# A change to a kernel

A Trainium2 kernel in raw Bass. Each change is traced through the code before it is run; then its result is given, and at the end why.

## The inputs

From the reference program:

~~~python
D_MODEL = 1024
BATCH = 1
SEQ = 512
DEPTH = 1
EPS = 1e-6
D_MIX = D_MODEL
GLA_HEADS = 4
GLA_DK = 64
GLA_DV = 128
GLA_WIDTH = GLA_HEADS * GLA_DV
GLA_QK_WIDTH = GLA_HEADS * GLA_DK
GLA_GATE_RANK = 16
GLA_GATE_NORMALIZER = 16.0
GLA_CHUNK = 64
SSD_HEADS = 8
SSD_HEAD_DIM = 64
SSD_WIDTH = SSD_HEADS * SSD_HEAD_DIM
SSD_GROUPS = 2
SSD_STATE = 64
SSD_CONV = 4
SSD_CHUNK = 128
SSD_BC_WIDTH = SSD_GROUPS * SSD_STATE
SSD_CONV_DIM = SSD_WIDTH + 2 * SSD_BC_WIDTH
IN_SIZES = (GLA_QK_WIDTH, GLA_QK_WIDTH, GLA_WIDTH, GLA_GATE_RANK, GLA_WIDTH,
            SSD_WIDTH, SSD_CONV_DIM, SSD_HEADS)
IN_TOTAL = (2 * GLA_QK_WIDTH + 2 * GLA_WIDTH + GLA_GATE_RANK
            + SSD_WIDTH + SSD_CONV_DIM + SSD_HEADS)
PEER_HEADS = 8
PEER_KEYS = 128
PEER_EXPERTS = PEER_KEYS * PEER_KEYS
PEER_TOPK = 16
PEER_DQ = 256
PEER_HALF = PEER_DQ // 2
PEER_BLOCK = 128
DEPTH_2 = 2
CHUNK = 64
N_A_LAYERS = DEPTH_2 // 2
N_B_LAYERS = DEPTH_2 - N_A_LAYERS
GMLP_BLOCK = 128
LN_EPS = 1e-5
def setup_inputs(seed=0):
    out = dict(first_inputs(seed))
    for name, value in second_inputs(seed + 1).items():
        if name != "x":
            out[name + "_2"] = value
    return out
def setup_inputs(seed=0):
    import zlib
    import numpy as np
    out = dict(_drawn_inputs(seed))
    spreads = {}
    factors = {'gla_norm_w': 3.313,
     'a_ln_b_2': 6.16,
     'ssd_conv_b': 3.333,
     'ssd_norm_w': 4.134,
     'norm_ffn_w': 3.382}
    for name, (base, spread) in spreads.items():
        noise = np.random.default_rng([zlib.crc32(name.encode()), seed]).standard_normal(out[name].shape)
        drawn = base * np.exp(spread * noise) if base else spread * noise
        out[name] = jnp.asarray(drawn.astype(out[name].dtype))
    for name, factor in factors.items():
        out[name] = (out[name] * factor).astype(out[name].dtype)
    return out
~~~

## The kernel

This version passes the check below. Parts that the changes do not touch are left out, as marked.

~~~python
import numpy as np
import concourse.bass as bass
from concourse import mybir
from contextlib import ExitStack
F32 = mybir.dt.float32
F32R = mybir.dt.float32r
I32 = mybir.dt.int32
U32 = mybir.dt.uint32
ALU = mybir.AluOpType
ACT = mybir.ActivationFunctionType
AX = mybir.AxisListType
T = 512
WR = 4
SP = 64
ND = T - SP
EPS = 1e-6
LN_EPS = 1e-5
NEG = -3.0e38
COLS = {}
_n = 0
for _name, _k in (("mix", 8), ("ffn", 8), ("fin", 8), ("g2", 64), ("kv", 8), ("glab", 2), ("glan", 1),
                  ("cw", 24), ("cb", 6), ("dskip", 4), ("ssdn", 4), ("dtb", 1), ("alog", 1)):
    COLS[_name] = _n
    _n += _k
NVEC = _n
class Lane:
    def __init__(self, sem):
        self.sem, self.count, self.items = sem, 0, []
    def put(self, fns, after, sem=None, by=1):
        if sem is None:
            self.count += 1
            token = (self.sem, self.count)
        else:
            token = None
        self.items.append((fns, after, sem or self.sem, by))
        return token
    def emit(self, eng):
        seen = {}
        for fns, after, sem, by in self.items:
            for s, v in after:
                if seen.get(s.name, 0) < v:
                    seen[s.name] = v
                    eng.wait_ge(s, v)
            for fn in fns[:-1]:
                fn(eng)
            last = fns[-1]
            if last is not None:
                last(eng).then_inc(sem, by)
class Ring:
    def __init__(self, bufs):
        self.bufs, self.free, self.at = bufs, [[] for _ in bufs], 0
    def take(self):
        i = self.at % len(self.bufs)
        self.at += 1
        return i, self.bufs[i], list(self.free[i])
    def release(self, i, *tokens):
        self.free[i] = list(tokens)
def build_program(nc, A, out):
    ctx = ExitStack()
    def sb(name, shape, dt=F32, scope=None):
        return (scope or ctx).enter_context(nc.sbuf_tensor(name, shape, dt))
    def sem(name):
        return ctx.enter_context(nc.semaphore(name))
    pe_l, act_l, dve_l, pool_l, sp_l = (Lane(sem(n)) for n in ("s_pe", "s_act", "s_dve", "s_pool", "s_sp"))
    def pe(fns, *after):
        return pe_l.put(fns if isinstance(fns, list) else [fns], after)
    def act(fn, *after):
        return act_l.put([fn], after)
    def dve(fn, *after):
        return dve_l.put([fn], after)
    after_part = []
    def pool(fn, *after):
        t = pool_l.put([fn], (*after, *after_part))
        after_part.clear()
        return t
    def pool_part(fn, *after):
        t = pool(fn, *after, (pool_l.sem, pool_l.count))
        after_part.append(t)
        return t
    dma_counts = {}
    def dma(dst, src, s, *after, lane=None):
        (lane or sp_l).put([lambda e: e.dma_start(dst, src)], after, sem=s, by=16)
        dma_counts[s.name] = dma_counts.get(s.name, 0) + 16
        return s, dma_counts[s.name]
    def lasts():
        return [(l.sem, l.count) for l in (pe_l, act_l, dve_l, pool_l) if l.count]
    gA = nc.dram_tensor("gA_scratch", (128, 128, ND), F32, kind="Internal").ap()
    gG = nc.dram_tensor("gG_scratch", (128, 128, ND), F32, kind="Internal").ap()
# ... lines 89 to 94 left out
    tmpb = sb("tmpb", [128, 4, T])
# ... lines 96 to 104 left out
    ps = [ctx.enter_context(nc.psum_tensor(f"ps{i}", [128, T], F32)) for i in range(8)]
    def col(name, i=0, lo=0, hi=128):
        c = COLS[name] + i
        return vec[lo:hi, c:c + 1]
    tmp = Ring([tmpb[:, i, :] for i in range(4)])
    sq = Ring([sqb[:, i, :] for i in range(2)])
    banks = Ring(ps)
    s_in = sem("s_in")
# ... lines 113 to 117 left out
    c_iota = pool(lambda e: e.iota(iota[:, :], [[1, 128]], base=0, channel_multiplier=0,
                                   allow_small_or_imprecise_dtypes=True))
    wsem = [sem(f"s_w{i}") for i in range(4)]
    tiles = []
# ... lines 122 to 129 left out
    def load_tile():
        n = state["dma"]
        if n < len(tiles):
            after = w_ready.get(n - 4, ())
            raw_ready[n] = dma(wraw[:, n % 4, :], tiles[n], wsem[n % 4], *after)
            state["dma"] += 1
    def split_tile():
        n = state["split"]
        if n >= len(tiles):
            return
        r, s = n % 4, n % WR
        free = w_used.get(n - WR, ())
        th = act(lambda e: e.activation(wh[:, s, :], wraw[:, r, :], ACT.Copy), raw_ready[n], *free)
        tl = pool(lambda e: e.tensor_tensor(wl[:, s, :], wraw[:, r, :], wh[:, s, :].bitcast(F32), ALU.subtract),
                  raw_ready[n], th, *free)
        w_ready[n] = (th, tl)
        state["split"] += 1
        load_tile()
    def next_tile():
        n = state["use"]
        state["use"] += 1
        return n, n % WR, w_ready[n]
    def tile_used(n, token):
        w_used[n] = (token,)
        split_tile()
# ... lines 155 to 161 left out
    def three(o, ah, al, bh, bl, start, stop):
        return [lambda e: e.matmul(o, ah, bh, start=start, stop=False),
                lambda e: e.matmul(o, ah, bl, start=False, stop=False),
                lambda e: e.matmul(o, al, bh, start=False, stop=stop)]
    def linear(m_tiles, ready, evac, tiles_each=1, xh=None, xl=None, kcs=8, side=None, between=None, first=1, ring=None,
               late=None, warm=False, t0=0):
        xh, xl, ring = xh or Xh, xl or Xl, ring or banks
        m, last, held = 0, None, []
        while m < m_tiles:
            group = first if m == 0 else 1
            if warm and m == m_tiles - 1:
                sqrt_next()
            bs = [ring.take() for _ in range(group)]
            for q in range(tiles_each):
                ws = [next_tile() for _ in range(group)]
                per = kcs // tiles_each
                for k in range(per):
                    kc = q * per + k
                    for (b, bank, free), (n, s, wtok) in zip(bs, ws):
                        last = pe(three(bank[:, t0:T], wh[:, s, k * 128:(k + 1) * 128],
                                        wl[:, s, k * 128:(k + 1) * 128], xh[:, kc, t0:T], xl[:, kc, t0:T],
                                        kc == 0, kc == kcs - 1),
                                  *wtok, *free, *ready[kc])
                        if k == per - 1:
                            tile_used(n, last)
                    if between is not None:
                        between()
            held += [(m + i, b, bank, last) for i, (b, bank, free) in enumerate(bs)]
            m += group
            if late is not None and m < 4:
                continue
            if late is not None:
                late()
                late = None
            for i, b, bank, tok in held:
                ring.release(b, *evac(i, bank, tok))
                if side is not None:
                    side(i)
            held = []
        return last
    def linear_tok(ntiles, ready, evac, late=None):
# ... lines 203 to 219 left out
        return last
    def split_x(c, src, tok, after, use_pool):
        th = act(lambda e: e.activation(Xh[:, c, :], src, ACT.Copy), tok, *after)
        eng = pool if use_pool else dve
        tl = eng(lambda e: e.tensor_tensor(Xl[:, c, :], src, Xh[:, c, :].bitcast(F32), ALU.subtract), th, tok, *after)
        return th, tl
# ... lines 226 to 228 left out
    def sum_add(st, src, *toks):
        if not st:
            t = act(lambda e: e.activation(sqacc[:, :], src, ACT.Square), *toks, *acc_free)
            st.append(t)
            return t
        j, buf, free = sq.take()
        ts = act(lambda e: e.activation(buf, src, ACT.Square), *toks, *free)
        t = dve(lambda e: e.tensor_tensor(sqacc[:, :], sqacc[:, :], buf, ALU.add), ts, st[-1])
        sq.release(j, t)
        st.append(t)
        return ts
    def sum_done(st, scale, fixed=False, tokens=False):
# ... lines 241 to 244 left out
        b, bank, free = banks.take()
        tm = pe(lambda e: e.matmul(bank[:, :], ones[:, :], sqacc[:, :], start=True, stop=True), st[-1], c_ones, *free)
        acc_free = [tm]
        tq = act(lambda e: e.activation(rs, bank[:, :], ACT.Sqrt, bias=epsc[:, 0:1], scale=scale), tm, c_eps, *used)
# ... lines 249 to 251 left out
        if tokens:
            b, bank2, free = banks.take()
            tm = pe([lambda e, c=c: e.matmul(bank2[:, c:c + 1], sqacc[:, c * 128:(c + 1) * 128], ones[:, 0:1],
                                             start=True, stop=True) for c in range(4)], st[-1], *free)
            acc_free = [tm]
            tq = act(lambda e: e.activation(rst4[:, i, :], bank2[:, 0:4], ACT.Sqrt, bias=epsc[:, 0:1], scale=scale),
# ... lines 258 to 265 left out
    def stage_norm(st, tokens=False):
        def late():
            _, norm_tok["t"], _, norm_tok["t4"] = sum_done(st, 1.0 / 1024, fixed=True, tokens=tokens)
        return late
    def sqrt_next():
        act(lambda e: e.activation(warmb[:, :], epsc[:, :], ACT.Sqrt), c_eps)
# ... lines 272 to 274 left out
    def fold(c, src, toks, w, i0, after):
        j, buf, free = tmp.take()
        t = dve(lambda e: e.tensor_scalar(buf, src[:, c, :], col(w, i0 + c), None, ALU.mult), d_vec, *toks, *free)
        r = split_x(c, buf, t, after, c > 0)
        tmp.release(j, *r)
        return r
    def norm_split(src, toks, w, i0, rs, tr, after):
        ready = []
        for c in range(8):
            j, buf, free = tmp.take()
            t = dve(lambda e, b=buf, c=c: e.scalar_tensor_tensor(out=b, in0=src[:, c, :], scalar=col(w, i0 + c),
                                                                 in1=rs, op0=ALU.mult, op1=ALU.mult),
                    tr, d_vec, *toks[c], *free)
            r = split_x(c, buf, t, after, c % 2 == 0)
            tmp.release(j, *r)
            ready.append(r)
        return ready
    def add_norm_fold(m, st, w, i0, htoks, after, w2=None, i2=0, tokens=False):
        rs, tr, _, _ = sum_done(st, 1.0 / 1024)
        new, ready = [], []
        for c in range(8):
            t = dve(lambda e, c=c: e.scalar_tensor_tensor(out=m[:, c, :], in0=m[:, c, :], scalar=col(w, i0 + c),
                                                          in1=rs, op0=ALU.mult, op1=ALU.mult), tr)
            eng = pool if w2 is None and c % 3 == 1 else dve
            t2 = eng(lambda e, c=c: e.tensor_tensor(hT[:, c, :], hT[:, c, :], m[:, c, :], ALU.add), t, *htoks[c])
            new.append((t2,))
            if w2 is not None:
                ready.append(fold(c, hT, new[c], w2, i2, after))
# ... lines 303 to 306 left out
        return new, ready, st
    for _ in range(2):
        load_tile()
    ready, st = [], []
    for c in range(8):
        ready.append(fold(c, hT, htoks[c], "mix", 0, []))
        if c % 2 == 0 and c < 4:
            split_tile()
    for _ in range(2):
        split_tile()
    for c in range(8):
        sum_add(st, hT[:, c, :], *htoks[c])
    s_c = sem("s_c")
    mixer = ExitStack()
    xs = sb("xs", [128, 6, T], scope=mixer)
    zs = sb("zs", [128, 4, T], scope=mixer)
    misc = sb("misc", [128, T], scope=mixer)
    gs = sb("gs", [128, 4, T], scope=mixer)
    acT_ = sb("acT", [8, T], scope=mixer)
    ea1 = sb("ea1", [8, 1], scope=mixer)
    tri = sb("tri", [128, 128], scope=mixer)
    p1 = pool(lambda e: e.memset(tri[:, :], 1.0))
    t_tri = pool(lambda e: e.affine_select(out=tri[:, :], in_=tri[:, :], compare_op=ALU.is_ge, fill=0.0, base=0,
                                           pattern=[[1, 128]], channel_multiplier=-1), p1)
    gla = ExitStack()
    xp = sb("xp", [128, 2, T + 4], scope=gla)
    cacc = sb("cacc", [128, 2, T], scope=gla)
    qT = sb("qT", [128, 2, T], scope=gla)
    kT = sb("kT", [128, 2, T], scope=gla)
    vt = sb("vt", [128, 4, T], scope=gla)
    w2 = sb("w2", [128, 256], scope=gla)
    d_w2 = dma(w2[32:48, :], A["w_gate2"], s_c)
    xpr = Ring([xp[:, i, :] for i in range(2)])
    car = Ring([cacc[:, i, :] for i in range(2)])
    t_xp0 = dve(lambda e: e.memset(xp[:, :, 0:4], 0.0))
    xs_tok, z_tok, q_tok, k_tok, g_tok, v_tok = {}, {}, {}, {}, {}, {}
    misc_tok = []
    def scaled(dst, bank, tok, *after):
        return dve(lambda e: e.tensor_tensor(dst, bank[:, :], RS, ALU.mult), tok, norm_tok["t"], *after)
    def silu(dst, bank, tok):
        j, buf, free = tmp.take()
        t = scaled(buf, bank, tok, *free)
        t2 = act(lambda e: e.activation(dst, buf, ACT.Silu), t)
        tmp.release(j, t2)
        return t2, t
    def evac_in(m, bank, tok):
        if m == 0:
            misc_tok.append(scaled(misc[:, :], bank, tok))
            return misc_tok
        if m < 3:
            q_tok[m - 1] = scaled(qT[:, m - 1, :], bank, tok)
            return [q_tok[m - 1]]
        k_tok[m - 3] = scaled(kT[:, m - 3, :], bank, tok)
        return [k_tok[m - 3]]
    def evac_rest(m, bank, tok):
        if m < 4:
            g_tok[m], t = silu(gs[:, m, :], bank, tok)
            return [t]
        if m < 10:
            c = m - 4
            i, buf, free = xpr.take()
            t = scaled(buf[:, 3:3 + T], bank, tok, t_xp0, *free)
            j, acc, free2 = car.take()
            t1 = dve(lambda e: e.tensor_scalar(acc, buf[:, 0:T], col("cw", c), None, ALU.mult), t, d_vec, *free2)
            for k in range(1, 4):
                t1 = dve(lambda e, k=k: e.scalar_tensor_tensor(out=acc, in0=buf[:, k:k + T],
                                                               scalar=col("cw", 6 * k + c), in1=acc,
                                                               op0=ALU.mult, op1=ALU.add), t1)
            xpr.release(i, t1)
            xs_tok[c] = act(lambda e: e.activation(xs[:, c, :], acc, ACT.Silu, bias=col("cb", c)), t1, d_vec)
            car.release(j, xs_tok[c])
            return [t]
        z_tok[m - 10], t = silu(zs[:, m - 10, :], bank, tok)
        return [t]
    linear(5, ready, evac_in, first=2, late=stage_norm(st, True))
    def evac_v(half, tc, bank, tok):
        v_tok[tc] = dve(lambda e: e.tensor_scalar(vt[:, tc, :], bank[:, :], RS4[:, tc:tc + 1], None, ALU.mult),
                        tok, norm_tok["t4"])
        return [v_tok[tc]]
    Gc = sb("Gc", [128, 2, T], scope=gla)
    eG = sb("eG", [128, 2, T], scope=gla)
    kin = sb("kin", [128, 2, T], scope=gla)
    kend = sb("kend", [128, 2, T], scope=gla)
    kendt = sb("kendt", [128, 4, 256], scope=gla)
    Sg = sb("Sg", [128, 2, 8, 128], scope=gla)
    gmask = sb("gmask", [128, 128], I32, scope=gla)
    gmf = kendt[:, 3, 0:128]
    m0 = pool(lambda e: e.memset(gmf, 1.0))
    m1 = pool(lambda e: e.affine_select(out=gmf, in_=gmf, compare_op=ALU.is_ge, fill=0.0, base=0,
                                        pattern=[[1, 128]], channel_multiplier=-1), m0)
    m2 = pool_part(lambda e: e.memset(kendt[0:64, 3, 64:128], 0.0), m1)
    t_gm = pool(lambda e: e.tensor_copy(gmask[:, :], gmf), m2)
    t_S0 = pool(lambda e: e.memset(Sg[:, :, 0, :], 0.0))
    qin_tok, kin_tok, kend_tok, dec_tok, kt_tok, s_tok, go_tok = {}, {}, {}, {}, {}, {}, {}
    y, acT = misc[0:8, :], acT_[:, :]
    z, lnz, u1 = cacc[0:8, 0, :], cacc[0:8, 1, :], kin[0:8, 0, :]
    scan_tok, ya, yb, fa, t1g = {}, {}, {}, {}, {}
    for m in range(2):
        b, bank, free = banks.take()
        t = pe(lambda e, m=m, bank=bank: e.matmul(bank[:, :], w2[32:48, m * 128:(m + 1) * 128], misc[32:48, :],
                                                  start=True, stop=True), d_w2, misc_tok[0], *free)
        ja, ya[m], fa = tmp.take()
        jb, yb[m], fb = tmp.take()
        t = act(lambda e, bank=bank, m=m: e.activation(ya[m], bank[:, :], ACT.Identity, bias=col("glab", m)),
                t, d_vec, *fa)
        banks.release(b, t)
        t1g[m] = (act(lambda e, m=m: e.activation(yb[m], ya[m], ACT.Abs), t, *fb), ja, jb)
    t = dve(lambda e: e.tensor_scalar(y, misc[0:8, :], col("dtb", 0, 0, 8), None, ALU.add), misc_tok[0], d_vec)
    t1 = act(lambda e: e.activation(z, y, ACT.Abs), t)
    t1 = act(lambda e: e.activation(z, z, ACT.Exp, scale=-1.0), t1)
    t3b = act(lambda e: e.activation(ea1[:, :], col("alog", 0, 0, 8), ACT.Exp), d_vec)
    for m in range(2):
        t2 = act(lambda e, m=m: e.activation(yb[m], yb[m], ACT.Exp, scale=-1.0), t1g[m][0])
        t1g[m] = (t2, *t1g[m][1:])
    t2 = dve(lambda e: e.tensor_scalar(u1, z, 1.0, None, ALU.add), t1)
    t3 = act(lambda e: e.activation(lnz, u1, ACT.Ln), t2)
    t4 = dve(lambda e: e.scalar_tensor_tensor(out=z, in0=u1, scalar=-1.0, in1=z, op0=ALU.add, op1=ALU.subtract), t2)
    t5 = dve(lambda e: e.reciprocal(u1, u1), t4, t3)
    t5 = dve(lambda e: e.tensor_tensor(z, z, u1, ALU.mult), t5)
# ... lines 426 to 434 left out
    for m in range(2):
        t2, ja, jb = t1g[m]
        t2 = act(lambda e, m=m: e.activation(yb[m], yb[m], ACT.Ln, bias=1.0), t2)
        t3 = dve(lambda e, m=m: e.scalar_tensor_tensor(out=ya[m], in0=ya[m], scalar=0.0, in1=yb[m], op0=ALU.min,
                                                       op1=ALU.subtract), t2)
        for c in range(8):
            cs = slice(c * 64, c * 64 + 64)
            t4 = dve(lambda e, m=m, cs=cs: e.tensor_tensor_scan(Gc[:, m, cs], ones[:, 0:64], ya[m][:, cs], 0.0,
                                                                ALU.mult, ALU.add), t3, c_ones)
        tmp.release(ja, t4)
        tmp.release(jb, t3)
        scan_tok[m] = t4
    linear_tok(4, ready, evac_v)
    def gla_steps():
# ... lines 449 to 476 left out
        for c in range(7):
# ... lines 478 to 480 left out
            for m in range(2):
                b, bank, free = banks.take()
                t = pe(lambda e, tc=tc, r=r, m=m, bank=bank: e.matmul(
                    bank[:, 0:256], kendt[r:r + 64, tc, m * 128:(m + 1) * 128], vt[r:r + 64, tc, m * 256:(m + 1) * 256],
                    start=True, stop=True), kt_tok[tc], v_tok[tc], *free)
                for p in range(2):
                    q = dve(lambda e, p=p, m=m, c=c, bank=bank: e.scalar_tensor_tensor(
# ... lines 488 to 498 left out
        def att_make(h):
            m, r = h // 2, 64 * (h % 2)
            b, bank, free = banks.take()
            t = pe([lambda e, c=c: e.matmul(bank[:, c * 128:(c + 1) * 128], kin[r:r + 64, m, c * 128:(c + 1) * 128],
                                            qT[r:r + 64, m, c * 128:(c + 1) * 128], start=True, stop=True)
                    for c in range(4)], kin_tok[m], qin_tok[m], *free)
            j, ab, af = attr.take()
            for c in range(4):
                cs = slice(c * 128, c * 128 + 128)
                t2 = dve(lambda e, cs=cs: e.copy_predicated(ab[:, cs], gmask[:, :], bank[:, cs]), t, t_gm, t_att0, *af)
            banks.release(b, t2)
            made[h] = (j, ab, t2)
        def att_use(h):
            m, r = h // 2, 64 * (h % 2)
# ... lines 513 to 515 left out
            for tc in range(4):
                fns.append(lambda e, tc=tc: e.matmul(bank[:, tc * 128:(tc + 1) * 128], vt[:, tc, h * 128:(h + 1) * 128],
                                                     ab[:, tc * 128:(tc + 1) * 128], start=True, stop=False))
                for i in range(2):
                    c = 2 * tc + i
# ... lines 521 to 527 left out
            rs, tr, _, _ = sum_done(st, 1.0 / 128)
            ja, ya, fa = tmp.take()
            t1 = dve(lambda e: e.scalar_tensor_tensor(out=ya, in0=bank[:, :], scalar=col("glan"), in1=rs,
                                                      op0=ALU.mult, op1=ALU.mult), tr, d_vec, *fa)
            banks.release(b, t1)
            go_tok[h] = dve(lambda e: e.tensor_tensor(gs[:, h, :], ya, gs[:, h, :], ALU.mult), t1, g_tok[h])
            tmp.release(ja, go_tok[h])
        att_make(0)
        yield
# ... lines 537 to 539 left out
            att_use(h)
            yield
    steps = gla_steps()
    x_free = linear(12, ready, evac_rest, side=lambda m: next(steps, None))
    for _ in steps:
        pass
    fence = lasts()
    gla.close()
    ssd = ExitStack()
    acB = sb("acB", [128, 8, T], scope=ssd)
    ead = sb("ead", [128, 4, 8], scope=ssd)
    dtt = sb("dtt", [128, 4, 8], scope=ssd)
    act_ = sb("actok", [128, 4, 8], scope=ssd)
    dte = sb("dte", [128, 4, 8], scope=ssd)
    Bt = sb("Bt", [128, 4, 128], scope=ssd)
    Xd = sb("Xd", [128, 4, T], scope=ssd)
    Xw = sb("Xw", [128, 3, T], scope=ssd)
    Ss = sb("Ss", [128, 4, 256], scope=ssd)
    scm = sb("scm", [128, 2, T], scope=ssd)
    LT = sb("LT", [128, 4, T], scope=ssd)
    b, bank, free = banks.take()
    fns = []
    for tc in range(4):
        for k, src in ((0, y), (1, acT)):
            fns.append(lambda e, tc=tc, k=k, src=src, bank=bank: e.transpose(
                bank[:, (tc * 2 + k) * 8:(tc * 2 + k) * 8 + 8], src[:, tc * 128:(tc + 1) * 128], ident[0:8, 0:8]))
    t = pe(fns, t_ac, c_ident, *free)
    bv = bank[:, 0:64].rearrange("p (c k h) -> p c k h", k=2, h=8)
    t_dtt = dve(lambda e: e.tensor_copy(dtt[:, :, :], bv[:, :, 0, :]), t)
    t_act = dve(lambda e: e.tensor_copy(act_[:, :, :], bv[:, :, 1, :]), t)
    banks.release(b, t_act)
    acB_tok = {}
    for h in range(8):
        b, bank, free = banks.take()
        t = pe(lambda e, h=h, bank=bank: e.matmul(bank[:, :], ident[0:8, h:h + 1].to_broadcast([8, 128]), acT,
                                                  start=True, stop=True), t_ac, c_ident, *free)
        acB_tok[h] = act(lambda e, h=h, bank=bank: e.activation(acB[:, h, :], bank[:, :], ACT.Copy), t, *fence)
        banks.release(b, acB_tok[h])
    acl = acB[:, :, :].rearrange("p h (c i) -> p c h i", i=128)[:, :, :, 127]
    x_free = linear(2, ready, lambda m, bank, tok: evac_rest(m + 12, bank, tok))
    mix_ready = {}
    for h in range(4):
        mix_ready[h] = split_x(h, gs[:, h, :], go_tok[h], [x_free], True)
    t_ead = act(lambda e: e.activation(ead[:, :, :], acl, ACT.Exp), acB_tok[7])
    t = dve(lambda e: e.tensor_tensor(dte[:, :, :], acl, act_[:, :, :], ALU.subtract), acB_tok[7], t_act)
    t_dte = act(lambda e: e.activation(dte[:, :, :], dte[:, :, :], ACT.Exp), t)
    xd_tok, xw_tok, bt_tok = {}, {}, {}
    for tc in range(4):
        cols = slice(tc * 128, tc * 128 + 128)
        b, bank, free = banks.take()
        t = pe([lambda e, m=m, cols=cols, bank=bank: e.transpose(bank[:, m * 128:(m + 1) * 128], xs[:, m, cols],
                                                                 ident[:, :]) for m in range(4)],
               *[xs_tok[m] for m in range(4)], *free)
        xd_tok[tc] = dve(lambda e, tc=tc, bank=bank: e.tensor_tensor(
            Xd[:, tc, :].rearrange("p (h d) -> p h d", d=64), bank[:, :].rearrange("p (h d) -> p h d", d=64),
            dtt[:, tc, :].unsqueeze(2).to_broadcast([128, 8, 64]), ALU.mult), t, t_dtt)
        banks.release(b, xd_tok[tc])
        if tc == 3:
            continue
        xw_tok[tc] = dve(lambda e, tc=tc: e.tensor_tensor(
            Xw[:, tc, :].rearrange("p (h d) -> p h d", d=64), Xd[:, tc, :].rearrange("p (h d) -> p h d", d=64),
            dte[:, tc, :].unsqueeze(2).to_broadcast([128, 8, 64]), ALU.mult), xd_tok[tc], t_dte)
        b, bank, free = banks.take()
        t = pe(lambda e, cols=cols, bank=bank: e.transpose(bank[:, 0:128], xs[:, 4, cols], ident[:, :]),
               xs_tok[4], *free)
        bt_tok[tc] = act(lambda e, tc=tc, bank=bank: e.activation(Bt[:, tc, :], bank[:, 0:128], ACT.Copy), t)
        banks.release(b, bt_tok[tc])
    ss_tok = {}
    for c in range(3):
        b, bank, free = banks.take()
        t = pe(lambda e, c=c, bank=bank: e.matmul(bank[:, :], Bt[:, c, :], Xw[:, c, :], start=True, stop=True),
               bt_tok[c], xw_tok[c], *free)
        for g in range(2):
            p = slice(64 * g, 64 * g + 64)
            if c == 0:
                q = dve(lambda e, g=g, p=p, bank=bank: e.tensor_copy(Ss[p, 1, :], bank[p, g * 256:(g + 1) * 256]), t)
                continue
            for j in range(4):
                hh = 4 * g + j
                q = dve(lambda e, g=g, p=p, j=j, hh=hh, c=c, bank=bank: e.scalar_tensor_tensor(
                    out=Ss[p, c + 1, j * 64:(j + 1) * 64], in0=Ss[p, c, j * 64:(j + 1) * 64],
                    scalar=ead[p, c, hh:hh + 1],
# ... lines 622 to 626 left out
    for g in range(2):
        p = slice(64 * g, 64 * g + 64)
        b, bank, free = banks.take()
        t = pe([lambda e, p=p, c=c, bank=bank: e.matmul(bank[:, c * 128:(c + 1) * 128], xs[p, 4, c * 128:(c + 1) * 128],
                                                        xs[p, 5, c * 128:(c + 1) * 128], start=True, stop=True)
                for c in range(4)], xs_tok[4], xs_tok[5], *free)
        scm_tok[g] = dve(lambda e, g=g, bank=bank: e.tensor_tensor(
# ... lines 634 to 638 left out
    def ssd_make(h):
        g = h // 4
        p = slice(64 * g, 64 * g + 64)
        jl, lt, lf = ltr.take()
        for c in range(4):
            cols = slice(c * 128, c * 128 + 128)
            t = dve(lambda e, cols=cols, c=c: e.tensor_scalar(
                lt[:, cols], acB[:, h, cols], act_[:, c, h:h + 1], 0.0, ALU.subtract, ALU.min),
                acB_tok[h], t_act, *lf)
        t = act(lambda e: e.activation(lt, lt, ACT.Exp), t)
        jc, ce, cf = tmp.take()
        t_c = act(lambda e: e.activation(ce[p, :], acB[p, h, :], ACT.Exp), acB_tok[h], *cf)
        head[h] = (jl, lt, t, jc, ce, t_c)
    def ssd_use(h):
        g, j, hp, m = h // 4, h % 4, h % 2, h // 2
        p, op = slice(64 * g, 64 * g + 64), slice(64 * hp, 64 * hp + 64)
        jl, lt, t, jc, ce, t_c = head[h]
        t_m = dve(lambda e: e.tensor_tensor(lt, lt, scm[:, g, :], ALU.mult), t, scm_tok[g])
        t_c = dve(lambda e: e.tensor_tensor(ce[p, :], ce[p, :], xs[p, 5, :], ALU.mult), t_c, xs_tok[5])
        if hp == 0:
            obs[m] = banks.take()
        obank = obs[m][1]
        fns = []
        for c in range(4):
            cols = slice(c * 128, c * 128 + 128)
            fns.append(lambda e, c=c, cols=cols: e.matmul(
                obank[op, cols], Xd[:, c, h * 64:(h + 1) * 64], lt[:, cols], start=True, stop=(c == 0)))
            if c:
                fns.append(lambda e, c=c, cols=cols: e.matmul(
                    obank[op, cols], Ss[p, c, j * 64:(j + 1) * 64], ce[p, cols], start=False, stop=True))
        t = pe(fns, t_m, t_c, ss_tok[3], *xd_tok.values(), *obs[m][2])
        ltr.release(jl, t)
        tmp.release(jc, t)
        return t
    def ssd_gate(m, t):
        obank = obs[m][1]
        t1 = dve(lambda e: e.scalar_tensor_tensor(out=xs[:, m, :], in0=xs[:, m, :], scalar=col("dskip", m),
                                                  in1=obank[:, :], op0=ALU.mult, op1=ALU.add), t)
        banks.release(obs[m][0], t1)
        yz_tok[m] = dve(lambda e: e.tensor_tensor(zs[:, m, :], zs[:, m, :], xs[:, m, :], ALU.mult), t1, z_tok[m])
    def ssd_norm(g):
        st = []
        for m in (2 * g, 2 * g + 1):
            sum_add(st, zs[:, m, :], yz_tok[m])
        rs, tr, _, _ = sum_done(st, 1.0 / 256)
        for m in (2 * g, 2 * g + 1):
            ja, ya, fa = tmp.take()
            t2 = dve(lambda e, m=m, ya=ya: e.scalar_tensor_tensor(
                out=ya, in0=zs[:, m, :], scalar=col("ssdn", m), in1=rs, op0=ALU.mult, op1=ALU.mult), tr, *fa)
            mix_ready[4 + m] = split_x(4 + m, ya, t2, [x_free], m % 2 == 0)
            tmp.release(ja, *mix_ready[4 + m])
    for h in range(3):
        ssd_make(h)
    for h in range(8):
        t = ssd_use(h)
        if h + 3 < 8:
            ssd_make(h + 3)
        if h % 2 == 1:
            ssd_gate(h // 2, t)
        if h == 5:
            ssd_norm(0)
    ssd_norm(1)
    fence = lasts()
    ssd.close()
    mixer.close()
    new = {}
    st = []
    def evac_add(m, bank, tok):
        new[m] = (dve(lambda e: e.tensor_tensor(hT[:, m, :], hT[:, m, :], bank[:, :], ALU.add), tok, *htoks[m]),)
        sum_add(st, hT[:, m, :], *new[m])
        return list(new[m])
    x_free = linear(8, [mix_ready[c] for c in range(8)], evac_add, first=2, warm=True)
    htoks = [new[m] for m in range(8)]
    rs, tr, _, _ = sum_done(st, 1.0 / 1024)
    ready = norm_split(hT, htoks, "ffn", 0, rs, tr, [x_free])
    peer = ExitStack()
    iT = sb("iT", [128, 3, T], scope=peer)
    gl = sb("gl", [128, 4, ND], scope=peer)
    idx = sb("idx", [128, 64], U32, scope=peer)
    gsp = sb("gsp", [128, 64], scope=peer)
    hid = sb("hid", [128, 64], scope=peer)
    top = ExitStack()
    qb = sb("qb", [128, 2, T], scope=top)
    kb = sb("kb", [128, 16, 128], scope=top)
    sS = sb("sS", [128, 3, T], scope=top)
    sR = sb("sR", [128, 4, 128], scope=top)
    tv = sb("tv", [128, 4, 16, 16], scope=top)
    ti = sb("ti", [128, 4, 16, 16], U32, scope=top)
    tif = sb("tif", [128, 2, 16, 16], scope=top)
    cand = sb("cand", [128, 2, 256], scope=top)
    cand2 = sb("cand2", [128, 2, 256], scope=top)
    bs_ = sb("bs_", [128, 4, 8, 16], scope=top)
    bp = sb("bp", [128, 4, 8, 16], U32, scope=top)
    bab = sb("bab", [128, 2, 128], U32, scope=top)
# ... lines 733 to 744 left out
    def evac_q_late(m, bank, tok):
        i, qq, qf = qbr.take()
        t = act(lambda e: e.activation(qq, bank[:, :], ACT.Copy), tok, *qf, *fence)
        pend.append((m, i, qq, t))
        if len(pend) > 1:
            scores(*pend.pop(0))
        return [t]
    def scores(m, i, qq, t):
        b2, bank2, f2 = banks.take()
        t2 = pe([lambda e, tc=tc: e.matmul(bank2[:, tc * 128:(tc + 1) * 128], qq[:, tc * 128:(tc + 1) * 128], kb[:, m, :],
                                           start=True, stop=True) for tc in range(4)], t, t_kb, *f2)
        qbr.release(i, t2)
        js, ss, sf = ssr.take()
        t3 = act(lambda e: e.activation(ss, bank2[:, :], ACT.Copy), t2, *sf)
        banks.release(b2, t3)
        for tc in range(4):
# ... lines 761 to 770 left out
        ssr.release(js, td)
    linear(16, ready, evac_q_late, first=2)
    scores(*pend.pop(0))
    it_tok = {}
    tfr = {}
    def second_dve(tc):
# ... lines 777 to 792 left out
        t1 = dve(lambda e: e.tensor_scalar(bab[:, 0, :], bflat, 4, None, ALU.logical_shift_right), tb)
        t2 = dve(lambda e: e.tensor_scalar(bab[:, 1, :], bflat, 15, None, ALU.bitwise_and), tb)
        t3 = dve(lambda e: e.tensor_copy(baf[:, :, :], bab[:, :, :]), t1, t2)
        for w in range(2):
            o4 = oh16[:, w, :].rearrange("p (h k a) -> p h k a", k=16, a=16)
# ... lines 798 to 810 left out
    def second_exp(tc, t, last):
        k2 = tc % 2
        g = slot[:, k2, 2, :]
        g3 = g.rearrange("p (h k) -> p h k", k=16)
        t = act(lambda e: e.activation(g, g, ACT.Exp), t)
        t = dve(lambda e: e.tensor_reduce(den[:, :], g3, AX.X, ALU.add), t)
        t = dve(lambda e: e.reciprocal(den[:, :], den[:, :]), t)
        t = dve(lambda e: e.tensor_tensor(g3, g3, den[:, :].unsqueeze(2).to_broadcast([128, 8, 16]), ALU.mult), t)
        return t, last
    sp_tok = {}
    def sparse_index(t, last):
        ta = dve(lambda e: e.scalar_tensor_tensor(out=ef[:, :], in0=slot[0:64, 0, 0, :], scalar=128.0,
                                                  in1=slot[0:64, 0, 1, :], op0=ALU.mult, op1=ALU.add), last)
        ta = dve(lambda e: e.tensor_copy(eu[:, :], ef[:, :]), ta)
        s_i = sem("s_idx")
        for s in range(2):
            rows, cs = slice(64 * s, 64 * s + 64), slice(64 * s, 64 * s + 64)
            dma(idx[rows, :], eu[:, cs], s_i, ta, *fence)
            sp_tok["idx"] = dma(gsp[rows, :], slot[0:64, 0, 2, cs], s_i, t, *fence)
        tfr[0] = [sp_tok["idx"]]
    def second_transpose(tc, t, last):
        k2 = tc % 2
        b, bank, free = banks.take()
        t = pe([lambda e, w=w: e.transpose(bank[:, w * 128:(w + 1) * 128], slot[:, k2, w, :], ident[:, :])
                for w in range(3)], t, last, *free)
        t = act(lambda e: e.activation(iT[:, :, tc * 128:(tc + 1) * 128],
                                       bank[:, 0:384].rearrange("p (w t) -> p w t", w=3), ACT.Copy), t)
        banks.release(b, t)
        tfr[tc] = [t, *(tfr[0] if tc == 0 else [])]
        it_tok[tc] = t
    gsc = {}
    def gate_setup():
        top_fence = lasts()
        top.close()
        gsc["s"] = ExitStack()
        gsc["gb"] = sb("gbuf", [128, 128, 128], scope=gsc["s"])
        oh = sb("oh", [128, 8, 2, 128], scope=gsc["s"])
        gsc["oh"] = Ring([oh[:, i, :, :] for i in range(8)])
        gsc["fence"] = top_fence
        gsc["store"] = []
        gsc["made"] = []
        gsc["sem"] = sem("s_g")
    def gate_make(tt):
        j, o, of = gsc["oh"].take()
        tc = tt // 128
        ta = dve(lambda e: e.tensor_scalar(o[:, 0, :], iota[:, :], iT[:, 0, tt:tt + 1], iT[:, 2, tt:tt + 1],
                                           ALU.is_equal, ALU.mult), it_tok[tc], *of, *gsc["fence"])
        tb = dve(lambda e: e.tensor_scalar(o[:, 1, :], iota[:, :], iT[:, 1, tt:tt + 1], None, ALU.is_equal),
                 it_tok[tc], *of)
        gsc["made"].append((tt, j, o, ta, tb))
    def gate_use():
# ... lines 862 to 865 left out
        b, bank, free = gsc["bank"]
        t = pe(lambda e: e.matmul(bank[:, k * 128:(k + 1) * 128], o[:, 0, :], o[:, 1, :], start=True, stop=True),
               ta, tb, *free)
        gsc["oh"].release(j, t)
# ... lines 870 to 879 left out
    def evac_u(m, bank, tok):
        i, g, gf = glr.take()
        t = act(lambda e: e.activation(g, bank[:, SP:T], ACT.Gelu), tok, *gf, *fence)
        gelu_pend.append((m, i, g, t))
        if len(gelu_pend) > 1:
            store_u()
        return [t]
    def store_u():
        m, i, g, t = gelu_pend.pop(0)
        ga_store[m] = dma(gA[m, :, :], g, s_ga[i], t)
        glr.release(i, ga_store[m])
# ... lines 891 to 911 left out
    row, fetched = {}, {}
    def gather(dst, src, k, s, *after):
        col_k = idx[:, k:k + 1]
        pool_l.put([lambda e: e.indirect_dma_start(out=dst, out_offset=None, in_=src,
                                                   in_offset=bass.IndirectOffsetOnAxis(ap=col_k, axis=0))],
                   (sp_tok["idx"], *after), sem=s, by=16)
        dma_counts[s.name] = dma_counts.get(s.name, 0) + 16
        return s, dma_counts[s.name]
    def row_sums():
        row["tmp"] = [tmp.take() for _ in range(4)]
        row["sq"] = [sq.take() for _ in range(2)]
        free = [x for q in row["tmp"] + row["sq"] for x in q[2]]
        x3 = fetch[0].rearrange("p (c t) -> p c t", t=128)
        for s in range(2):
            row["sum"] = dve(lambda e, s=s: e.tensor_tensor(
                x3[:, :, 64 * s:64 * s + 64], Xh[:, :, 0:SP].bitcast(F32), Xl[:, :, 0:SP].bitcast(F32), ALU.add),
                *free, *[t for r in ready for t in r])
# ... lines 929 to 941 left out
    def row_dot(k):
        g = fetch[k % 2]
        row[k] = dve(lambda e: e.tensor_tensor_reduce(out=g, in0=g, in1=xrow, scale=1.0, scalar=0.0, op0=ALU.mult,
                                                      op1=ALU.add, accum_out=hid[:, k:k + 1]), fetched[k], row["x"])
        if k > 0 and k + 1 < 64:
            fetched[k + 1] = gather(fetch[(k + 1) % 2], A["un"], k + 1, s_f[(k + 1) % 2], row[k - 1])
        if k == 63:
            for q in row["tmp"]:
                tmp.release(q[0], row[k], row[k - 1])
            for q in row["sq"]:
                sq.release(q[0], row[k])
    def side(m):
        for what, x in plan.get(m, ()):
# ... lines 955 to 992 left out
    def load_h(m):
        i, la, lg = m % 4, vst["la"], vst["lg"]
        dma(la[:, i, :], gA[m, :, :], s_la[i], *l_free.get(m - 4, ()), *vst["fence"], ga_store[m])
        l_ready[m] = dma(lg[:, i, :], gG[m, :, :], s_la[i])
    def make_h(m):
        i, j = m % 4, m % 3
        la, lg, Hh, Hl = vst["la"], vst["lg"], vst["Hh"], vst["Hl"]
        t = dve(lambda e: e.tensor_tensor(la[:, i, :], la[:, i, :], lg[:, i, :], ALU.mult), l_ready[m])
        free = h_used.get(m - 3, ())
        th = act(lambda e: e.activation(Hh[:, j, :], la[:, i, :], ACT.Copy), t, *free)
        tl = dve(lambda e: e.tensor_tensor(Hl[:, j, :], la[:, i, :], Hh[:, j, :].bitcast(F32), ALU.subtract), th)
        h_ready[m] = (th, tl)
        l_free[m] = (th, tl)
    def between():
        if gsc.get("made"):
            gate_use()
    x_free = linear(128, ready, evac_u, side=side, between=between, t0=SP)
    while gelu_pend:
        store_u()
    acc = [banks.take() for _ in range(8)]
    Hh, Hl = vst["Hh"], vst["Hl"]
    def second(m, s, wtok, dc):
        cs = slice(dc * 128, dc * 128 + 128)
        return pe(three(acc[dc][1][:, SP:T], wh[:, s, cs], wl[:, s, cs], Hh[:, m % 3, :], Hl[:, m % 3, :],
                        m == 0, m == 127), *wtok, *h_ready[m], *acc[dc][2])
# ... lines 1018 to 1024 left out
    def v_get(k):
        if k < 64:
            vgot[k] = gather(vg[:, k % 3, :], A["v"], k, s_vg[k % 3], *vst["fence"],
                             *([vsum[k - 3]] if k >= 3 else []))
    def v_add(k):
        if k == 0:
            vsum[k] = dve(lambda e: e.tensor_scalar(va[:, :], vg[:, 0, :], hid[:, 0:1], None, ALU.mult),
                          vgot[0], t_hid)
        else:
            vsum[k] = dve(lambda e: e.scalar_tensor_tensor(out=va[:, :], in0=vg[:, k % 3, :], scalar=hid[:, k:k + 1],
                                                           in1=va[:, :], op0=ALU.mult, op1=ALU.add),
                          vgot[k], vsum[k - 1])
# ... lines 1037 to 1054 left out
    for dc in range(8):
# ... lines 1056 to 1059 left out
        t = pe(lambda e, dc=dc: e.matmul(acc[dc][1][:, 0:SP], va[:, dc * 128:(dc + 1) * 128], foldI[:, :],
                                         start=True, stop=True), vsum[63], t_fold)
        new[dc] = (dve(lambda e, dc=dc: e.tensor_tensor(hT[:, dc, :], hT[:, dc, :], acc[dc][1][:, :], ALU.add),
                       t, *htoks[dc]),)
# ... lines 1064 to 1070 left out
    ready, st = [], []
# ... lines 1072 to 1092 left out
    def evac_vn(half, tc, bank, tok):
        t = act(lambda e: e.activation(vn[:, tc, half * 512:(half + 1) * 512], bank[:, :], ACT.Gelu_apprx_tanh,
                                       scale=RS4[:, tc:tc + 1]), tok, norm_tok["t4"], *fence)
        v_toks[tc, half] = dve(lambda e: e.bn_stats(lnst[:, tc, half, :], vn[:, tc, half * 512:(half + 1) * 512]),
                               t, *fence)
        return [t]
    linear_tok(8, ready, evac_vn, late=stage_norm(st, True))
    leps = sb("leps", [128, 1], scope=ga)
    c_leps = pool(lambda e: e.memset(leps[:, :], LN_EPS), *fence)
# ... lines 1102 to 1112 left out
    def evac_u2(m, bank, tok):
        j, buf, free = tmp.take()
        t = dve(lambda e: e.tensor_tensor(buf, bank[:, :], RS, ALU.mult), tok, norm_tok["t"], *free)
        u_tok[m] = act(lambda e: e.activation(uT[:, m, :], buf, ACT.Gelu_apprx_tanh), t)
        tmp.release(j, u_tok[m])
        return [t]
    def gating(g):
        b, bank, free = banks.take()
        t = pe([lambda e, n=n: e.matmul(bank[:, n * 128:(n + 1) * 128], vn[:, n, g * 128:(g + 1) * 128],
                                        wsT[:, g, :], start=True, stop=True) for n in range(4)],
               *vtok.values(), t_ws, *free)
        t = dve(lambda e: e.tensor_tensor(
            mo[:, g, :].rearrange("p (n i) -> p n i", i=128), bank[:, :].rearrange("p (n i) -> p n i", i=128),
            lngb[:, 2, g * 128:(g + 1) * 128].unsqueeze(1).to_broadcast([128, 4, 128]), ALU.add), t, d_a)
        banks.release(b, t)
        gate_tok[g] = dve(lambda e: e.tensor_tensor(mo[:, g, :], mo[:, g, :], uT[:, g, :], ALU.mult), t, u_tok[g])
    def side_a(m):
        if m >= 2:
            gating(m - 2)
            if m == 7:
                gating(6)
    x_free = linear(8, ready, evac_u2, side=side_a)
    gating(7)
    ready = [split_x(g, mo[:, g, :], gate_tok[g], [x_free], g % 2 == 0) for g in range(8)]
    st = []
    def evac_mo(m, bank, tok):
        t = act(lambda e: e.activation(uT[:, m, :], bank[:, :], ACT.Copy), tok, gate_tok[m])
        return [t, sum_add(st, uT[:, m, :], t)]
    x_free = linear(8, ready, evac_mo, first=2, warm=True)
    htoks, ready, st = add_norm_fold(uT, st, "g2", 8, htoks, [x_free], "g2", 16)
# ... lines 1143 to 1153 left out
            def evac_up(m, bank, tok):
                j, b, free = tmp.take()
                t = act(lambda e: e.activation(b, bank[:, :], ACT.Relu), tok, *free)
                t2 = dve(lambda e: e.tensor_tensor(b, b, RS, ALU.mult), t, norm_tok["t"])
                t2 = dve(lambda e: e.tensor_tensor(b, b, b, ALU.mult), t2)
                th = dve(lambda e: e.tensor_copy(Fh[:, m, :], b), t2, *fence, *f_free)
                tl = dve(lambda e: e.tensor_tensor(Fl[:, m, :], b, Fh[:, m, :].bitcast(F32), ALU.subtract), th)
                tmp.release(j, tl)
                fr[m] = (th, tl)
                return [t]
            x_free = linear(16, ready, evac_up, first=2 - half, late=late if half == 0 else None)
            def evac_dn(m, bank, tok):
                if half == 0:
                    toks[m] = (act(lambda e: e.activation(fo[:, m, :], bank[:, :], ACT.Copy), tok, *fence),)
                else:
                    toks[m] = (dve(lambda e: e.tensor_tensor(fo[:, m, :], fo[:, m, :], bank[:, :], ALU.add),
                                   tok, *toks[m]),)
                    sum_add(st, fo[:, m, :], *toks[m])
                return list(toks[m])
            f_free = [linear(8, [fr[m] for m in range(16)], evac_dn, tiles_each=2, xh=Fh, xl=Fl, kcs=16,
                             warm=half == 1)]
        htoks, ready, st = add_norm_fold(fo, st, "g2", 32 * layer + 24, htoks, [x_free], nxt, n0)
# ... lines 1176 to 1178 left out
    htoks, ready, st, fence = ffn(0, htoks, ready, st, fence, "kv", 0)
# ... lines 1180 to 1188 left out
    def evac_k(m, bank, tok):
        kt[m] = dve(lambda e: e.tensor_tensor(kTs[:, m, :], bank[:, :], RS, ALU.mult), tok, norm_tok["t"], *fence)
        return [kt[m]]
    linear(8, ready, evac_k, first=2, late=stage_norm(st, True))
    def evac_v2(half, tc, bank, tok):
        vtk[tc, half] = act(lambda e: e.activation(vs[:, tc, half * 512:(half + 1) * 512], bank[:, :], ACT.Copy,
                                                   scale=RS4[:, tc:tc + 1]), tok, norm_tok["t4"], *fence)
        return [vtk[tc, half]]
    x_free = linear_tok(8, ready, evac_v2)
    ready = [fold(c, hT, htoks[c], "g2", 32, [x_free]) for c in range(8)]
    def evac_q2(m, bank, tok):
        qt[m] = dve(lambda e: e.scalar_tensor_tensor(out=qTs[:, m, :], in0=bank[:, :], scalar=0.125, in1=RS,
                                                     op0=ALU.mult, op1=ALU.mult), tok, *fence)
        return [qt[m]]
    def part(*which):
        r = Ring([ps[i] for i in which])
        r.free = [banks.free[i] for i in which]
        return r
    sc_banks, tr_banks, o_banks, q_banks = part(0, 1, 2), part(3, 4), part(5), part(6, 7)
    s_b = [sem("s_b0"), sem("s_b1")]
    OFF = [0, 128, 384, 768]
    JOF = [0, 512, 896, 1152]
    bias_free = {}
    bias_tok = {}
    def load_bias(h):
        i = h % 2
        t = dma(bias[:, i, :], A["relb"][h, :, :], s_b[i], *bias_free.get(h - 2, ()), *fence)
        bias_tok[h] = pool_part(lambda e: e.memset(bias[0:64, i, 448:512], -1e30), t)
# ... lines 1217 to 1226 left out
        for I in range(4):
# ... lines 1228 to 1234 left out
        for I in range(4):
# ... lines 1236 to 1248 left out
    def att_exp(h):
        i, tn = h % 3, p_tok[h]
        for I in range(4):
            n = 128 * (I + 1)
            te = act(lambda e, n=n, I=I: e.activation(sc_[:, i, OFF[I]:OFF[I] + n], sc_[:, i, OFF[I]:OFF[I] + n],
                                                      ACT.Exp, bias=mx[:, i, 1, I:I + 1],
                                                      accum_out=mx[:, i, 2, I:I + 1]), tn)
        p_tok[h] = te
    def att_weights(h):
        i = h % 3
        tt = dve(lambda e: e.reciprocal(mx[:, i, 2, :], mx[:, i, 2, :]), p_tok[h])
        for I in range(4):
            n = 128 * (I + 1)
            p_tok[h] = dve(lambda e, n=n, I=I: e.tensor_scalar(
                sc_[:, i, OFF[I]:OFF[I] + n], sc_[:, i, OFF[I]:OFF[I] + n], mx[:, i, 2, I:I + 1], None, ALU.mult), tt)
    def att_step(h):
        i, ip, m, r = h % 3, h % 2, h // 2, 64 * (h % 2)
        free = h_free.get(h - 2, ())
        def trs(bank, o, J):
            return [lambda e, I=I: e.transpose(bank[:, o + (I - J) * 128:o + (I - J + 1) * 128],
                                               sc_[:, i, OFF[I] + J * 128:OFF[I] + (J + 1) * 128], ident[:, :])
                    for I in range(J, 4)]
# ... lines 1271 to 1300 left out
    def side_q(m):
        if m == 0:
            att_scores(0)
            att_exp(0)
            att_scores(1)
            att_exp(1)
            att_weights(0)
        else:
            att_step(2 * m - 2)
            att_step(2 * m - 1)
    x_free = linear(8, ready, evac_q2, side=side_q, ring=q_banks)
    ready = [split_x(c, qTs[:, c, :], at_tok[c], [x_free], True) for c in range(7)]
# ... lines 1313 to 1315 left out
    for r_, which in ((sc_banks, (0, 1, 2)), (tr_banks, (3, 4)), (o_banks, (5,)), (q_banks, (6, 7))):
# ... lines 1317 to 1320 left out
    def evac_mo2(m, bank, tok):
        t = act(lambda e: e.activation(kTs[:, m, :], bank[:, :], ACT.Copy), tok, *after_att)
        return [t, sum_add(st, kTs[:, m, :], t)]
    x_free = linear(8, ready, evac_mo2, first=2, warm=True)
    htoks, ready, st = add_norm_fold(kTs, st, "g2", 40, htoks, [x_free], "g2", 48)
    fence = lasts()
    at.close()
    htoks, ready, st, fence = ffn(1, htoks, ready, st, fence, None, 0)
# ... lines 1329 to 1336 left out
        def body(eng, lane=lane):
            lane.emit(eng)
        reg(body)
    ctx.close()
def _tiles(w):
    k, m = w.shape
    return np.ascontiguousarray(w.reshape(k // 128, 128, m // 128, 128).transpose(2, 1, 0, 3)).reshape(
        -1, 128, k)
def _tiles_tok(w):
    k, m = w.shape
    return np.ascontiguousarray(w.reshape(4, 2, 128, m // 512, 512).transpose(3, 0, 2, 1, 4)).reshape(-1, 128, 1024)
def _up_down(up, down):
    u = _tiles(up).reshape(2, 16, 128, 1024)
    d = [_tiles(down[i * 2048:(i + 1) * 2048]).reshape(8, 128, 2, 1024).transpose(0, 2, 1, 3).reshape(16, 128, 1024)
         for i in range(2)]
    return u, d
# ... lines 1353 to 1386 left out
    def cols(x):
        return x.reshape(-1, 128).T
# ... lines 1389 to 1396 left out
def kernel(**inputs):
# ... lines 1398 to 1402 left out
    for name, a in laid.items():
        arrays[f"in_{name}"] = a
        aps[name] = nc.dram_tensor(f"in_{name}", a.shape, F32, kind="ExternalInput").ap()
    out = nc.dram_tensor("out_T", (1024, T), F32, kind="ExternalOutput").ap()
# ... lines 1407 to 1410 left out
~~~

## The check

Each version is built for the chip and then run in the instruction-level simulator with its race detector on. The run must end, and the outputs must be finite and agree with the reference within bounds. A version can fail by a data race, a semaphore race, a deadlock, NaN or inf, wrong values, a read of memory that it has not written, or a refusal by the build. The simulator fills memory that was never written with NaN and refuses most reads of bytes that still belong to an earlier tile. The race detector takes semaphore waits and drains, with what follows from them, as order. Queue order serves between TensorE's matmuls and transposes, except in the row-tile case below; on another engine it does not order a compute instruction's write after an earlier compute instruction's read, whatever the distance. It also counts as data races, when nothing orders them, two engines on one PSUM bank and 32-partition quadrant, reads included; two matmuls from different row tiles of one tiling mode into one bank and quadrant; and two Pool instructions in which different Q7 cores both read or both write the same 16 partitions, the cores being counted from each operand's start partition. A wait on an engine's compute instruction covers its earlier compute instructions. Most reads of SBUF or PSUM bytes last written under another tensor's name are refused, padding included.

## Change 1, to the kernel above

~~~diff
--- before.py
+++ after.py
@@ -343,11 +343,11 @@
     misc_tok = []
     def scaled(dst, bank, tok, *after):
         return dve(lambda e: e.tensor_tensor(dst, bank[:, :], RS, ALU.mult), tok, norm_tok["t"], *after)
-    def silu(dst, bank, tok):
-        j, buf, free = tmp.take()
+    def silu(dst, bank, tok, ring=tmp):
+        j, buf, free = ring.take()
         t = scaled(buf, bank, tok, *free)
         t2 = act(lambda e: e.activation(dst, buf, ACT.Silu), t)
-        tmp.release(j, t2)
+        ring.release(j, t2)
         return t2, t
     def evac_in(m, bank, tok):
         if m == 0:
@@ -376,7 +376,7 @@
             xs_tok[c] = act(lambda e: e.activation(xs[:, c, :], acc, ACT.Silu, bias=col("cb", c)), t1, d_vec)
             car.release(j, xs_tok[c])
             return [t]
-        z_tok[m - 10], t = silu(zs[:, m - 10, :], bank, tok)
+        z_tok[m - 10], t = silu(zs[:, m - 10, :], bank, tok, sq)
         return [t]
     linear(5, ready, evac_in, first=2, late=stage_norm(st, True))
     def evac_v(half, tc, bank, tok):
@@ -576,10 +576,6 @@
         acB_tok[h] = act(lambda e, h=h, bank=bank: e.activation(acB[:, h, :], bank[:, :], ACT.Copy), t, *fence)
         banks.release(b, acB_tok[h])
     acl = acB[:, :, :].rearrange("p h (c i) -> p c h i", i=128)[:, :, :, 127]
-    x_free = linear(2, ready, lambda m, bank, tok: evac_rest(m + 12, bank, tok))
-    mix_ready = {}
-    for h in range(4):
-        mix_ready[h] = split_x(h, gs[:, h, :], go_tok[h], [x_free], True)
     t_ead = act(lambda e: e.activation(ead[:, :, :], acl, ACT.Exp), acB_tok[7])
     t = dve(lambda e: e.tensor_tensor(dte[:, :, :], acl, act_[:, :, :], ALU.subtract), acB_tok[7], t_act)
     t_dte = act(lambda e: e.activation(dte[:, :, :], dte[:, :, :], ACT.Exp), t)
@@ -687,9 +683,15 @@
                 out=ya, in0=zs[:, m, :], scalar=col("ssdn", m), in1=rs, op0=ALU.mult, op1=ALU.mult), tr, *fa)
             mix_ready[4 + m] = split_x(4 + m, ya, t2, [x_free], m % 2 == 0)
             tmp.release(ja, *mix_ready[4 + m])
+    mix_ready = {}
     for h in range(3):
         ssd_make(h)
     for h in range(8):
+        if h in (0, 2):
+            x_free = linear(1, ready, lambda m, bank, tok, h=h: evac_rest(12 + h // 2, bank, tok))
+        if h == 3:
+            for i in range(4):
+                mix_ready[i] = split_x(i, gs[:, i, :], go_tok[i], [x_free], True)
         t = ssd_use(h)
         if h + 3 < 8:
             ssd_make(h + 3)
~~~

### Trace

1. The diff, in its order.
- `silu` gains `ring=tmp`; its take and release go through that ring.
- `evac_rest` for m >= 10 passes `sq`, so the z evacuations (m = 10 to 13) stage in `sqb` instead of `tmpb`.
- The block after `acl` goes: `linear(2, ...)` with m + 12, `mix_ready = {}` and four `split_x` calls that write `Xh`/`Xl` chunks 0 to 3.
- `mix_ready = {}` moves to just before the first `ssd_make`.
- In the h loop, h = 0 and h = 2 each run `linear(1, ...)` with `evac_rest(12 + h // 2)`. At h = 3 the four `split_x` calls run.

2. Shape and legality of the new staging buffer. `sq = Ring([sqb[:, i, :] for i in range(2)])`, and `sum_add` already squares a [128, T] source into such a slot. `scaled` writes [128, T] from `bank[:, :]` times `RS` on VectorE, then ScalarE reads it with Silu. One input is PSUM and the other SBUF, as the operand rules need. The write comes before the read, under the same tensor name.

3. Ordering on the `sq` slots. Inside `silu`: take, `scaled(..., *free)`, Silu waiting on t, `ring.release(j, t2)`. Nothing else is traced between take and release. z m = 10 takes one slot and m = 11 the other. The next takes are m = 12 at h = 0 and m = 13 at h = 2, each waiting on the stored free tokens. If the slot was last used by `sum_add`, the token is the VectorE add that read the buffer, and that add waited on the Square that wrote it. In the reverse direction, in `ssd_norm(0)` the second `sum_add` takes a slot whose token is a Silu (ScalarE), and its Square waits for it explicitly. That Silu waited for the VectorE write. Write after read and write after write are both covered by semaphores.

4. Does something hold an `sq` slot over those calls? The printed users are `sum_add`, which releases at once, and `row_sums`, much later. The partly left out `gla_steps` builds `attr` in unseen lines; whose bytes those are is not shown, and no guess is made.

5. What would `tmp` have done? Let s be the slot of head 0. Heads 0, 1, 2 take s, s+1, s+2; head 3 takes s+3 after `ssd_use(0)`; head 4 takes s after `ssd_use(1)`, and head 0 released s. With z on `sq`, no other `tmp.take` falls between the makes. Head 5 takes s+1 (head 1 released), head 6 s+2, head 7 s+3. At h = 5, `ssd_norm(0)` takes s and s+1, released by `ssd_use(4)` and `ssd_use(5)`, while heads 6 and 7 hold s+2 and s+3. The held slots are never handed out twice. In the GLA part there are only fewer takes than before, so a held slot comes round later, not earlier.

6. The m numbers. `linear(1)` has m = 0, group = first = 1, kcs = 8, and calls `evac(0, bank, tok)`. The lambda binds h by default: h = 0 gives `evac_rest(12)`, hence `z_tok[2]` and `zs[:, 2, :]`; h = 2 gives `evac_rest(13)`, hence `z_tok[3]`. Weight tiles come from `state["use"]`, a running count: after the twelve come the thirteenth and fourteenth, just as `linear(2)` took them. No other `linear` runs between, so each tile meets its own output column.

7. Consumers of z. `ssd_gate(0)` at h = 1 needs `z_tok[0]` (from m = 10), and `ssd_gate(1)` at h = 3 needs `z_tok[1]`. `ssd_gate(2)` at h = 5 needs `z_tok[2]`, set at h = 0; `ssd_gate(3)` at h = 7 needs `z_tok[3]`, set at h = 2. No key is missing.

8. Are `Xh`/`Xl` still the mixer's input at the two late linears? The printed writers in this region are the four `split_x` calls, now at h = 3, and those in `ssd_norm`, first called at h = 5. The linears are traced at h = 0 and h = 2, and the writers wait on `x_free`, which is the last matmul of the h = 2 linear. A wait on that TensorE count covers the h = 0 matmuls too. `ssd_norm` reads `x_free` when called, so it sees the new value. `ready` is not rebound until after the SSD part.

9. `RS` at h = 0 and h = 2. `scaled` waits on `norm_tok["t"]`, set by the `stage_norm` of `linear(5)` with `fixed=True`. The body of `sum_done` is partly left out, but its non-fixed calls (GLA heads) already ran before the old `linear(2)`, and `ssd_norm`'s first call comes at h = 5, after both. No new `sum_done` slips between.

10. PSUM banks. `ssd_use` takes a bank at even h and keeps it until `ssd_gate` at odd h. The h = 0 linear precedes the take of `obs[0]`. The h = 2 linear follows the release in `ssd_gate(0)` at h = 1 and precedes the take of `obs[1]`. Even otherwise one take in a ring of eight would not reach a held bank. Each linear bank is released on the `scaled` token, the only reader. Prior tenants' readers are in `*free`, so no two engines, nor two row tiles, share a bank and quadrant unordered.

11. Which waits left with the removed block? The SSD buffers overlay closed GLA buffers, so the fence matters. `acB_tok[0]` waits on `*fence` in the ScalarE lane ahead of the `ead` and `Bt` writes. VectorE reaches `dte`, `Xd`, `Xw`, `Ss`, `scm` and `LT` only after waiting on `acB_tok[7]`, which follows the fence. `dtt` and `act_` were written before the removed block and keep their own waits. The removed block supplied none of these orders.

12. Can the lanes deadlock? Every token in a wait is returned by an item already put, so the trace order is itself a valid execution order. For the h = 0 tile, `w_ready` was made when a tile four earlier was used. `tile_used` at h = 0 and h = 2 queues ScalarE and Pool splits that wait on earlier tokens and on DMAs whose own waits are earlier. That question closes with no forward edge.

13. The four moved splits. `split_x(i, gs[:, i, :], go_tok[i], [x_free], True)` reads `gs`, alive until `mixer.close()`, whose `fence = lasts()` is taken later. `mix_ready` is filled for 0 to 3 at h = 3, 4 and 5 in `ssd_norm(0)`, 6 and 7 in `ssd_norm(1)`, all before the output `linear(8)`. The new loop variable i is in the outer scope; printed closures using an i bind it locally.

14. Weighing. The riskiest new access is `scaled` writing an `sqb` slot while square sums share that ring; `ring.release(j, t2)` with `*free` closes it. The second is the late read of `Xh`/`Xl`, closed by `[x_free]` at h = 3. What remains is the unseen body of `gla_steps`. The forecast is a version that computes the same values with ordered accesses, and so passes.

Verdict before the run: it passes the check (chance of passing: 92 in 100).

### Result

The version passed the check.

## Why change 1 passed

A near version failed with a data race:

~~~text
RaceCondition: Single-core race (core 0)
WRITE(tmpb) without proper synchronization with prior op WRITE(tmpb) which is Activation instruction #104, but this WRITE is only synchronized with Activation instructions through #102.
Prior Instruction I-5339 : ACT Activation out=[dt.float32@tmpb_set:[[2048, 64], [1, 512]]] in=[dt.float32@acB_set+1024:[[4096, 64], [1, 512]], 0, 1, 0] func=ActivationFunctionType.Exp  update:S[s_act]++1
Current Instruction I-8670 : DVE TensorTensor wait:S[s_pe]>=241 out=[dt.float32@tmpb_set:[[2048, 128], [1, 512]]] in=[dt.float32@ps6_set:[[512, 128], [1, 512]], dt.float32@rsb_set+1024:[[1536, 128], [1, 512]]] op=AluOpType.mult  update:S[s_dve]++1
~~~

From that version to this one:

~~~diff
--- before.py
+++ after.py
@@ -344,9 +344,9 @@
     def scaled(dst, bank, tok, *after):
         return dve(lambda e: e.tensor_tensor(dst, bank[:, :], RS, ALU.mult), tok, norm_tok["t"], *after)
-    def silu(dst, bank, tok):
-        j, buf, free = tmp.take()
+    def silu(dst, bank, tok, ring=tmp):
+        j, buf, free = ring.take()
         t = scaled(buf, bank, tok, *free)
         t2 = act(lambda e: e.activation(dst, buf, ACT.Silu), t)
-        tmp.release(j, t2)
+        ring.release(j, t2)
         return t2, t
     def evac_in(m, bank, tok):
@@ -377,5 +377,5 @@
             car.release(j, xs_tok[c])
             return [t]
-        z_tok[m - 10], t = silu(zs[:, m - 10, :], bank, tok)
+        z_tok[m - 10], t = silu(zs[:, m - 10, :], bank, tok, sq)
         return [t]
     linear(5, ready, evac_in, first=2, late=stage_norm(st, True))
~~~

The easy place to break is the four-slot `tmp` ring. `Ring.take` hands out the next slot with whatever free tokens it stores and never checks that the holder has released it; that rule comes from the code. `ssd_make` holds a slot until `ssd_use` of the same head.

With `silu` on `tmp`, heads 0, 1, 2 take s, s+1, s+2. z m = 12 takes s+3, head 3 takes s, head 4 takes s+1. The `linear(1, ...)` at h = 2 then takes s+2 before `ssd_use(2)` releases it, so `free` carries old tokens.

The message shows this pair. The prior write is `ACT.Exp` on 64 partitions reading `acB_set+1024`, which is h = 2 at 512 elements a head. The current write is the VectorE multiply by `rsb_set+1024` into `tmpb`, ordered with ScalarE only through #102, not #104. On a chip the overwrite could spoil head 2's `ce` (not run).

Here `silu(zs[:, m - 10, :], bank, tok, sq)` leaves `tmp` to the heads and the norm. Head 3 takes s+3, and heads 4 to 7 take s to s+3, each released beforehand. The printed `sq` users in this region, `silu` and `sum_add`, release before another take.

The trace in hindsight. The forecast was right. Step 5 decided it: recounting gives head 3 on s+3, heads 4 to 7 on s to s+3, and `ssd_norm(0)` on s and s+1 while heads 6 and 7 hold the others. It asked "What would `tmp` have done?" but never counted the h = 2 collision on s+2, which the near run shows. Step 3 closed the `sq` side by tokens. Step 4, step 5's remark on the GLA part, step 3's placing of m = 10 and 11 on different slots and step 9's view of `sum_done` rested on left-out lines; the pass settles them for the checker only.

To carry over. When work that takes from a rotating ring is moved between a take and its later release, count the slots trip by trip, since this `Ring` returns stale free tokens for a slot still held. Check both the ring left and the ring joined.
